# A change to a kernel

A Trainium2 kernel in Tile. Each change is traced through the code before it is run; then its result is given, and at the end why.

## The inputs

From the reference program:

~~~python
D_MODEL = 1024
BATCH = 1
SEQ = 512
DEPTH = 2
N_MIXERS = 2
N_GLA_LAYERS = (DEPTH + 1) // 2
N_ATTN_LAYERS = DEPTH // 2
GRID_W = 64
GLA_HEADS = 4
GLA_KEY_DIM = D_MODEL // 2
GLA_VAL_DIM = D_MODEL
GLA_DK = GLA_KEY_DIM // GLA_HEADS
GLA_DV = GLA_VAL_DIM // GLA_HEADS
GLA_GATE_RANK = 16
GLA_GATE_NORMALIZER = 16.0
GLA_CHUNK = 64
GLA_IN_DIM = 2 * GLA_KEY_DIM + 2 * GLA_VAL_DIM + 2 * GLA_GATE_RANK
ATTN_HEAD_DIM = 128
ATTN_Q_HEADS = D_MODEL // ATTN_HEAD_DIM
ATTN_KV_HEADS = 2
ATTN_GROUP = ATTN_Q_HEADS // ATTN_KV_HEADS
ATTN_QKV_DIM = (ATTN_Q_HEADS + 2 * ATTN_KV_HEADS) * ATTN_HEAD_DIM
QUERY_BLOCK = 128
ROPE_THETA = 10000.0
ROPE_PAIRS_PER_AXIS = ATTN_HEAD_DIM // 4
D_FF = 2816
CONV_WIDTH = 3
NORM_EPS = 1e-6
kernel_name = 'hybrid_gla_gqa2drope_convffn_encoder'
_drawn_inputs = setup_inputs
def setup_inputs(seed: int = 0) -> dict:
    key = jax.random.key(seed)
    ks = jax.random.split(key, 20)
    nrm = lambda k, shape, s: jax.random.normal(k, shape, jnp.float32) * s
    NG, NA = N_GLA_LAYERS, N_ATTN_LAYERS
    return {
        'x': nrm(ks[0], (BATCH, SEQ, D_MODEL), 1.0),
        'norm_mix': 1.0 + nrm(ks[1], (DEPTH, D_MODEL), 0.01),
        'norm_ffn': 1.0 + nrm(ks[2], (DEPTH, D_MODEL), 0.01),
        'gla_w_in': nrm(ks[3], (NG, D_MODEL, GLA_IN_DIM), D_MODEL ** -0.5),
        'gla_w_gate_up_f': nrm(ks[4], (NG, GLA_GATE_RANK, GLA_KEY_DIM), GLA_GATE_RANK ** -0.5),
        'gla_b_gate_f': nrm(ks[5], (NG, GLA_KEY_DIM), 0.1),
        'gla_w_gate_up_b': nrm(ks[6], (NG, GLA_GATE_RANK, GLA_KEY_DIM), GLA_GATE_RANK ** -0.5),
        'gla_b_gate_b': nrm(ks[7], (NG, GLA_KEY_DIM), 0.1),
        'gla_norm': 1.0 + nrm(ks[8], (NG, GLA_DV), 0.01),
        'gla_w_out': nrm(ks[9], (NG, GLA_VAL_DIM, D_MODEL), GLA_VAL_DIM ** -0.5),
        'attn_w_qkv': nrm(ks[10], (NA, D_MODEL, ATTN_QKV_DIM), D_MODEL ** -0.5),
        'attn_q_norm': 1.0 + nrm(ks[11], (NA, ATTN_HEAD_DIM), 0.01),
        'attn_k_norm': 1.0 + nrm(ks[12], (NA, ATTN_HEAD_DIM), 0.01),
        'attn_w_out': nrm(ks[13], (NA, ATTN_Q_HEADS * ATTN_HEAD_DIM, D_MODEL),
                          (ATTN_Q_HEADS * ATTN_HEAD_DIM) ** -0.5),
        'ffn_w_up': nrm(ks[14], (DEPTH, D_MODEL, 2 * D_FF), D_MODEL ** -0.5),
        'ffn_w_conv': nrm(ks[15], (DEPTH, CONV_WIDTH, 2 * D_FF), CONV_WIDTH ** -0.5),
        'ffn_b_conv': nrm(ks[16], (DEPTH, 2 * D_FF), 0.01),
        'ffn_w_down': nrm(ks[17], (DEPTH, D_FF, D_MODEL), D_FF ** -0.5),
    }
def setup_inputs(seed=0):
    import zlib
    import numpy as np
    out = dict(_drawn_inputs(seed))
    spreads = {}
    factors = {'norm_mix': 4.313,
     'norm_ffn': 5.795,
     'gla_b_gate_f': 2.853,
     'gla_b_gate_b': 2.903,
     'gla_norm': 8.0,
     'attn_q_norm': 38.552,
     'attn_k_norm': 45.035,
     'ffn_b_conv': 16.48}
    for name, (base, spread) in spreads.items():
        noise = np.random.default_rng([zlib.crc32(name.encode()), seed]).standard_normal(out[name].shape)
        drawn = base * np.exp(spread * noise) if base else spread * noise
        out[name] = __import__('jax').numpy.asarray(drawn.astype(out[name].dtype))
    for name, factor in factors.items():
        out[name] = (out[name] * factor).astype(out[name].dtype)
    return out
~~~

## The kernel

This version passes the check below. Parts that the changes do not touch are left out, as marked.

~~~python
import collections
from contextlib import ExitStack
import concourse.bass as bass
from concourse import mybir
from concourse._compat import with_exitstack
from concourse.masks import make_identity, make_lower_triangular
F32 = mybir.dt.float32
F32R = mybir.dt.float32r
U8 = mybir.dt.uint8
AF = mybir.ActivationFunctionType
ALU = mybir.AluOpType
P = 128
S = 512
D = 1024
KC = D // P
NT = S // P
EPS = 1e-6
GH, DK, DV = 4, 128, 256
CHUNK = 64
QH, HD = 8, 128
DFF = 2816
FC = DFF // P
SEG_BANKS = (("acc", "acc", "pt", "pt"), ("s", "s", "acc", "acc"), ("acc", "pt", "pt", "s"), ("s", "acc", "acc", "acc"))
GATE_STEPS, GATE_LAG = (0, 2, 5, 7, 10, 12, 15, 17), 2
LAGS = (4, 6)
Q_STEPS = {1: (0, (4,) * 4), 2: (4, (3, 3, 2, 2, 2, 2, 2)), 3: (11, (2,) * 8)}
Q_READY = {1: (4, (3, 3, 2, 1, 1, 0, 1)), 2: (11, (3, 2, 2, 1, 1, 1, 0, 1)), 3: (19, (3, 2, 2, 1, 1, 1, 0, 1))}
O_STEPS = (22, 23, 25, 27, 29, 31, 32, 33, 34, 35, 36, 37)
PC_NORM = 0
PC_BG = PC_NORM + 32
PC_QK = PC_BG + 8
PC_N = PC_QK + 4
@with_exitstack
def hybrid_encoder_kernel(
    ctx: ExitStack,
# ... lines 36 to 42 left out
    scan_mask: bass.AP,
    w_vg: bass.AP,
    w_r: bass.AP,
    w_kq: bass.AP,
# ... lines 47 to 53 left out
):
    nc = tc.nc
    pe, act, dve, pool, sync = nc.tensor, nc.scalar, nc.vector, nc.gpsimd, nc.sync
    mm = pe.matmul
    cp = ctx.enter_context(tc.tile_pool(name="cp", bufs=1))
    sp = ctx.enter_context(tc.tile_pool(name="sp", bufs=1))
    pp = ctx.enter_context(tc.tile_pool(name="pp", bufs=1, space=bass.MemoryType.PSUM))
    uid = [0]
    def nm(s):
        uid[0] += 1
        return f"{s}{uid[0]}"
    PS = {"acc": 3, "s": 2, "pt": 2, "po": 1}
    def bank(tag, n):
        return pp.tile([P, S], F32, tag=tag, bufs=PS[tag], name=nm(n))
    def pair(tag, bufs, dt, n):
        return sp.tile([P, 2 * S], dt, tag=tag, bufs=bufs, name=nm(n))
    def big(dt, n):
        return pair("g", 22, dt, n)
    def tmp(tag, n, w=S):
        return sp.tile([P, w], F32, tag=tag, bufs={"u": 4, "t": 6, "sq": 3}[tag], name=nm(n))
    def tiny(w, n, tag="tiny"):
        return sp.tile([P, 8], F32, tag=tag, bufs={"tiny": 36, "tiny2": 4}[tag], name=nm(n))[:, :w]
    x = [cp.tile([P, S], F32, name=f"x{c}") for c in range(KC)]
    prm = cp.tile([P, PC_N], F32, name="prm")
    class Weights:
        def __init__(self):
            self.todo, self.made, self.raw, self.by_dma, self.pending = [], {}, {}, [], []
        def add(self, src):
            for i in range(src.shape[0]):
                self.todo += [(src, i, 0), (src, i, 1)]
        def make(self, key):
            src, i, h = key
            if h == 0 and (id(src), i) not in self.raw:
                t = sp.tile([P, 4 * S], F32, tag="raw", bufs=2, name=nm("raw"))
                sync.dma_start(t, src[i])
                self.raw[id(src), i] = t
            r = self.raw[id(src), i][:, h * 2 * S : (h + 1) * 2 * S]
            hi, lo = pair("wh", 3, F32R, "wh"), pair("wl", 3, F32R, "wl")
            if any(src is a and i < n for a, n in self.by_dma):
                act.activation(hi, r, AF.Copy)
                act.activation(lo, r, AF.Copy, scale=-1.0)
                self.pending.append((lo, r))
            else:
                self.split(hi, lo, r, 2 if src is w_vg and i < 2 else 1, src is w_vg and i == 0 and h == 0)
            self.made[id(src), i, h] = (hi, lo)
        def flush(self):
            for lo, r in self.pending:
                pool.dma_start(lo.bitcast(F32), r, accum_op=ALU.add)
            self.pending = []
        def split(self, hi, lo, r, pieces, first):
            n = 2 * S // pieces
            for q in range(pieces):
                sl = slice(q * n, (q + 1) * n)
                if first and q == 0:
                    dve.tensor_copy(hi[:, sl], r[:, sl])
                else:
                    act.activation(hi[:, sl], r[:, sl], AF.Copy)
                dve.tensor_tensor(lo[:, sl], r[:, sl], hi[:, sl].bitcast(F32), ALU.subtract)
        def half(self, src, n):
            key = (id(src), n // 2, n % 2)
            self.flush()
            while key not in self.made:
                self.make(self.todo.pop(0))
            if self.todo:
                self.make(self.todo.pop(0))
            return self.made.pop(key)
    W = Weights()
    up = [w_up[i] for i in range(2)]
    down = [w_down[i] for i in range(2)]
    for a in (w_vg, w_kq, w_gout, up[0], down[0]):
        W.add(a)
    qk_order = [w_akq[i : i + 1] for i in range(w_akq.shape[0])]
    for a in qk_order[:2] + [w_av] + qk_order[2:] + [w_aout, up[1], down[1]]:
        W.add(a)
    W.by_dma += [(a, 1) for a in qk_order + [w_av]] + [(w_aout, 2)]
    act.dma_start(prm, par)
    raw = [sp.tile([P, 4 * S], F32, tag="raw", bufs=2, name=f"first{i}") for i in range(2)]
    for c in range(KC):
        sync.dma_start(x[c], xT[c * P : (c + 1) * P, :])
        r = slice((c % 4) * S, (c % 4 + 1) * S)
        sync.dma_start(raw[c // 4][:, r], w_vg[c // 4, :, r])
        W.raw[id(w_vg), c // 4] = raw[c // 4]
    eye = tmp("sq", "eye")[:, :P]
    make_identity(nc, eye)
    identr = cp.tile([P, P], F32R, name="ident")
    dve.tensor_copy(identr, eye)
    ident = identr.bitcast(F32)
    two = tmp("u", "two")
    dve.memset(two[:, :P], 2.0 ** -5)
    dve.memset(two[:, P : 2 * P], -(2.0 ** -6))
    warm = bank("po", "warm")
    for i in range(8):
        mm(warm[:, :P], two[:, :P], two[:, P : 2 * P], start=i == 0, stop=i == 7)
    halfneg = cp.tile([P, 8], F32, name="halfneg")
    dve.tensor_copy(halfneg, warm[:, :8])
    ones = cp.tile([P, 1], F32, name="ones")
    dve.memset(ones, 1.0 / D)
    bd = cp.tile([P, 2], F32, name="bd")
    dve.memset(bd, 0.0)
    dve.memset(bd[0:64, 0:1], 1.0 / HD)
    dve.memset(bd[64:128, 1:2], 1.0 / HD)
    def rsqrt_eps(src, w, n, scale=None, tag="tiny"):
        t = tiny(w, n, tag)
        if scale is None:
            dve.tensor_scalar(t, src, EPS, None, ALU.add)
        else:
            dve.tensor_scalar(t, src, scale, EPS, ALU.mult, ALU.add)
        r = tiny(w, n, tag)
        pool.tensor_tensor(r, t, halfneg[:, :w], ALU.pow)
        return r
    def bcast_rows(cols):
        ps = bank("po", "bc")
        for j in range(NT):
            pe.transpose(ps[:, j * P : (j + 1) * P], cols[j], ident)
        return ps
    class Norm:
        def __init__(self, idx):
            self.idx = idx
            self.ss = None
            self.hl = [None] * KC
            self.done = 0
        def chunk(self, c, late=False):
            self.high(c)
            self.low(c)
            if not late:
                self.square(c)
        def weight(self, c):
            return prm[:, PC_NORM + self.idx * KC + c : PC_NORM + self.idx * KC + c + 1]
        def high(self, c):
            t = pair("xhl", 8, F32R, "xhl")
            act.activation(t[:, :S], x[c], AF.Copy, scale=self.weight(c))
            self.hl[c] = (t[:, :S], t[:, S:])
        def low(self, c):
            hi, lo = self.hl[c]
            dve.scalar_tensor_tensor(lo, x[c], self.weight(c), hi.bitcast(F32), ALU.mult, ALU.subtract)
        def square(self, c):
            q = tmp("sq", "sq")
            act.activation(q, x[c], AF.Square)
            if self.ss is None:
                self.ss = q
            else:
                dve.tensor_tensor(self.ss, self.ss, q, ALU.add)
            self.done += 1
        def tokens(self):
            assert self.done == KC
            ps = bank("po", "ms")
            for j in range(NT):
                mm(ps[:, j : j + 1], self.ss[:, j * P : (j + 1) * P], ones, start=True, stop=True)
            self.ms = ps[:, :NT]
            r = rsqrt_eps(self.ms, NT, "rtok")
            self.rtok = cp.tile([P, NT], F32, name=nm("rtok"))
            dve.tensor_copy(self.rtok, r)
        def rows(self):
            b = bcast_rows([self.rtok[:, j : j + 1].to_broadcast([P, P]) for j in range(NT)])
            self.R = sp.tile([P, S], F32, tag="R", bufs=1, name=nm("R"))
            dve.tensor_copy(self.R, b)
    def mm3(ps, wh, wl, mh, ml, start, stop):
        mm(ps, wh, mh, start=start, stop=False)
        mm(ps, wh, ml, start=False, stop=False)
        mm(ps, wl, mh, start=False, stop=stop)
    def feature_steps(wh, wl, hl, ps):
        for k in range(KC):
            sl = slice(k * P, (k + 1) * P)
            mm3(ps, wh[:, sl], wl[:, sl], *hl[k], k == 0, k == KC - 1)
            if k == 2:
                W.flush()
            yield
    def feature_tile(*a):
        for _ in feature_steps(*a):
            pass
    def token_steps(src, i0, hl, ps, width, per_half):
        for hf in range(KC // per_half):
            wh, wl = W.half(src, i0 + hf)
# ... lines 227 to 239 left out
    def token_tiles(*a):
        for _ in token_steps(*a):
            pass
    def out_steps(src, hl, nxt):
        pss, ws = {}, {}
        def part(ng, ks):
            if ng not in pss:
                pss[ng] = [bank("s" if ng % 2 else "acc", "op") for _ in range(2)]
            for k in ks:
                hf, kk = divmod(k, 4)
                if (ng, hf) not in ws:
                    ws[ng, hf] = W.half(src, ng * 2 + hf)
                wh, wl = ws[ng, hf]
                for i, (wt, mv) in enumerate(((wh, hl[k][0]), (wh, hl[k][1]), (wl, hl[k][0]))):
                    for n in range(2):
                        sl = slice((kk * 2 + n) * P, (kk * 2 + n + 1) * P)
                        mm(pss[ng][n], wt[:, sl], mv, start=k == 0 and i == 0, stop=k == KC - 1 and i == 2)
                W.flush()
                yield
        def end(ng):
            for n in range(2):
                c = ng * 2 + n
                dve.tensor_tensor(x[c], x[c], pss[ng][n], ALU.add)
                nxt.chunk(c)
        yield from part(0, range(6))
        yield from part(1, range(6))
        for ng in range(2):
            yield from part(ng, (6, 7))
            end(ng)
        for ng in (2, 3):
            yield from part(ng, range(KC))
            end(ng)
    def gla(norm, nxt):
# ... lines 273 to 281 left out
        g = [big(F32, "g") for _ in range(NT)]
        def seg(i, between=None):
            ps = [bank(tag, "vg") for tag in SEG_BANKS[i]]
            for n, _ in enumerate(token_steps(w_vg, i * 4, norm.hl, ps, S, 2)):
                if between is not None:
                    between(n)
            return ps
        def seg_out(ps, dst, h):
            for j in range(NT):
                o = dst[j][:, h * S : (h + 1) * S]
                r = norm.rtok[:, j : j + 1]
                dve.tensor_scalar(o, ps[j], r, None, ALU.mult)
        ps = seg(0)
# ... lines 295 to 300 left out
        smask = cp.tile([P, P], U8, name="smask")
# ... lines 302 to 304 left out
        cw = cp.tile([P, 2 * 2 * FC * 4], F32, name="cw")
        rraw = sp.tile([P, KC * 32], F32, tag="sq", bufs=3, name="rraw")
# ... lines 307 to 309 left out
        rw4 = rw.rearrange("p (k o c) -> p k o c", k=KC, o=4)
        act.activation(rw4[:, :, 0:3, :], rv.to_broadcast([P, KC, 3, 32]), AF.Copy)
        dve.tensor_tensor(rw4[:, :, 3:4, :], rv, rw4[:, :, 0:1, :].bitcast(F32), ALU.subtract)
        graw = sp.tile([P, 4 * S], F32, tag="raw", bufs=2, name="graw")
        for i in range(4):
            sync.dma_start(graw[i * 32 : (i + 1) * 32, : 2 * S], w_gate)
        gst = big(F32R, "gst")
        act.activation(gst, graw[:, : 2 * S], AF.Copy)
        pool.tensor_tensor(gst[64:96, :], graw[64:96, : 2 * S], gst[64:96, :].bitcast(F32), ALU.subtract)
        rp = bank("acc", "rp")
        for k in range(KC):
            for i in range(2):
                mm(rp, rw[:, k * P : (k + 1) * P], norm.hl[k][i], start=k == 0 and i == 0, stop=k == KC - 1 and i == 1)
        norm.rows()
        rf = tmp("u", "rf")
        dve.tensor_tensor(rf, rp, norm.R, ALU.mult)
        rst = sp.tile([P, S], F32R, tag="u", bufs=4, name="rst")
        act.activation(rst, rf, AF.Copy)
        dve.tensor_tensor(rst[32:64, :], rf[32:64, :], rst[32:64, :].bitcast(F32), ALU.subtract)
        EK, FK = {}, {}
        act.preload_act_table_set("natural_log_exp_and_others")
        def gate(n):
            h, d = divmod(n, 2)
            z = bank("po", "z")
            col = (d * GH + h) * P
            mm(z, gst[:, col : col + P], rst, start=True, stop=True)
            b = prm[:, PC_BG + d * GH + h : PC_BG + d * GH + h + 1]
            a = tmp("u", "ga")
            act.activation(a, z, AF.Abs, bias=b)
            m = tmp("u", "gm")
            dve.tensor_scalar(m, z, b, 0.0, ALU.add, ALU.min)
            act.activation(a, a, AF.Exp, scale=-1.0)
            act.activation(a, a, AF.Ln, bias=1.0)
            pool.tensor_tensor(m, m, a, ALU.subtract)
# ... lines 344 to 364 left out
        gates = [gate(n) for n in range(2 * GH)]
        def beside(n):
            for lag in (GATE_LAG, 0):
                if n - lag in GATE_STEPS:
                    next(gates[GATE_STEPS.index(n - lag)], None)
# ... lines 370 to 412 left out
            def upper():
                dve.copy_predicated(at3, msk, banks[1].rearrange("p (s c) -> p s c", c=P))
# ... lines 415 to 460 left out
        def tail(h):
            for c in (2 * h, 2 * h + 1):
                tp = bank("pt", "tp")
                for s in range(NT):
                    pe.transpose(tp[:, s * P : (s + 1) * P], g[s][:, c * P : (c + 1) * P], ident)
                t = pair("xhl", 8, F32R, "oT")
                act.activation(t[:, :S], tp, AF.Copy)
                dve.tensor_tensor(t[:, S:], tp, t[:, :S].bitcast(F32), ALU.subtract)
                oh[c] = (t[:, :S], t[:, S:])
        kqt = proj(0)
        for j in range(NT):
            act.activation(g[j], g[j], AF.Silu)
            pool.tensor_tensor(g[j].rearrange("p (h c) -> p h c", c=DV), g[j].rearrange("p (h c) -> p h c", c=DV),
                               gnw.rearrange("p (o c) -> p o c", o=1).to_broadcast([P, GH, DV]), ALU.mult)
        for h in range(GH):
            nxtk = proj(h + 1) if h + 1 < GH else None
            core(h, kqt, (lambda: tail(h - 1)) if h else None)
            kqt = nxtk
        sync.dma_start(cw, conv)
        osteps = out_steps(w_gout, oh, nxt)
        for _ in range(12):
            next(osteps)
        tail(GH - 1)
        for _ in osteps:
            pass
        return cw
    def ffn(layer, norm, cw, nxt):
        hl = []
        for m in range(FC):
            res, pss = [], []
            for t in range(2):
                ps = bank("s" if t else "acc", "up")
                feature_tile(*W.half(up[layer], 2 * m + t), norm.hl, ps)
                pss.append(ps)
                if m == 0 and t == 0:
                    norm.tokens()
                elif m == 0:
                    norm.rows()
            for t in range(2):
                ps = pss[t]
                cc = ((layer * 2 + t) * FC + m) * 4
                w = lambda i: cw[:, cc + i : cc + i + 1]
                u = tmp("u", "u")
                dve.tensor_tensor(u, ps, norm.R, ALU.mult)
                y = tmp("t", "y")
                act.activation(y, u, AF.Identity, scale=w(1), bias=w(3))
                dve.scalar_tensor_tensor(y[:, 1:], u[:, : S - 1], w(0), y[:, 1:], ALU.mult, ALU.add)
                dve.scalar_tensor_tensor(y[:, : S - 1], u[:, 1:], w(2), y[:, : S - 1], ALU.mult, ALU.add)
                res.append(y)
            act.activation(res[1], res[1], AF.Silu)
            dve.tensor_tensor(res[0], res[0], res[1], ALU.mult)
            t = big(F32R, "gu")
            act.activation(t[:, :S], res[0], AF.Copy)
            dve.tensor_tensor(t[:, S:], res[0], t[:, :S].bitcast(F32), ALU.subtract)
            hl.append((t[:, :S], t[:, S:]))
        cur, last = None, []
        for c in range(KC):
            ps = bank("acc", "dn")
            for k in range(FC):
                u = c * FC + k
                if u % 8 == 0:
                    cur = W.half(down[layer], u // 8)
                sl = slice((u % 8) * P, (u % 8 + 1) * P)
                if nxt is None and c == KC - 1 and k >= FC - 2:
                    last.append((cur[0][:, sl], cur[1][:, sl], *hl[k]))
                    continue
                mm3(ps, cur[0][:, sl], cur[1][:, sl], *hl[k], k == 0, k == FC - 1)
            for cols in (slice(0, S // 2), slice(S // 2, S)):
                for i, (wh, wl, mh, ml) in enumerate(last):
                    mm3(ps[:, cols], wh, wl, mh[:, cols], ml[:, cols], False, cols.stop == S and i == len(last) - 1)
            if nxt is not None or c < KC - 1:
                dve.tensor_tensor(x[c], x[c], ps, ALU.add)
                if nxt is not None:
                    nxt.chunk(c)
                else:
                    sync.dma_start(out[c * P : (c + 1) * P, :], x[c])
            else:
                for sl, queue in ((slice(0, S // 2), sync), (slice(S // 2, S), act)):
                    dve.tensor_tensor(x[c][:, sl], x[c][:, sl], ps[:, sl], ALU.add)
                    queue.dma_start(out[c * P : (c + 1) * P, sl], x[c][:, sl])
    def attention(norm, nxt):
        act.preload_act_table_set("natural_log_exp_and_others")
        cs = big(F32, "rope")
        sync.dma_start(cs, rope)
        cos, sin = cs[:, :S], cs[:, S:]
        eps = cp.tile([P, 2 * NT], F32, name="eps")
        eps = {1.0: eps[:, :NT], float(HD): eps[:, NT:]}
        by_block = lambda a: a.rearrange("p (j o) -> p j o", o=1).to_broadcast([P, NT, 2])
        by_two = lambda a: a.rearrange("p (j e) -> p j e", e=2)
        def scale_tok(sq, by, keep):
            ps = bank("pt", "hs")
            for j in range(NT):
                mm(ps[:, 2 * j : 2 * j + 2], sq[:, j * P : (j + 1) * P], bd, start=True, stop=True)
            t = tiny(8, "hs", "tiny2")
            dve.scalar_tensor_tensor(by_two(t), by_two(ps[:, :8]), by, by_block(eps[by]), ALU.mult, ALU.add)
            o = cp.tile([P, 8], F32, name=nm(keep))
            pool.tensor_tensor(o, t, halfneg, ALU.pow)
            return o
        def roped(i, wcol, by, keep, tag="acc"):
# ... lines 560 to 570 left out
            def turned(n):
                dst, src, w, tab = rt[n]
                dve.scalar_tensor_tensor(dst, src, w, tab, ALU.mult, ALU.mult)
# ... lines 574 to 587 left out
            def head(e):
                r = slice(64 * e, 64 * e + 64)
                sub.tensor_tensor(res[e][0:64, :], t[0][r, :], t[1][r, :], ALU.subtract)
                pool.tensor_tensor(res[e][64:128, :], t[2][r, :], t[3][r, :], ALU.add)
                return res[e]
            return head, sc
        def split(y, tile_):
            act.activation(tile_[:, :S], y, AF.Copy)
            dve.tensor_tensor(tile_[:, S:], y, tile_[:, :S].bitcast(F32), ALU.subtract)
        def whole(gen):
            while True:
                try:
                    next(gen)
                except StopIteration as e:
                    return e.value
# ... lines 603 to 616 left out
        def qpair(i, tag="acc"):
            head, sc = yield from roped(1 + i, PC_QK, float(HD), "qsc", tag)
            for e in range(2):
                y = head(e)
                yield
                t = big(F32R, "q")
                split(y, t)
                heads[2 * i + e] = (t, sc, e)
                yield
        def run(gen, n):
            for _ in range(n):
                next(gen)
# ... lines 629 to 638 left out
        kk = whole(kg)
        run(qg, 2)
        ps = [bank("acc" if j < 2 else "pt", "av") for j in range(NT)]
# ... lines 642 to 656 left out
        def scores(h, j):
            qt, sc, e = heads[h]
            kt = kk[h // 4]
            js = slice(j * P, (j + 1) * P)
            s = bank("s", "s")
            mm3(s, qt[:, js], qt[:, S + j * P : S + (j + 1) * P], kt[:, :S], kt[:, S:], True, True)
            scj = sc[:, 2 * j + e : 2 * j + e + 1]
            mx, nb, sm, rc = (tiny(1, n) for n in ("mx", "nb", "sm", "rc"))
            dve.reduce_max(mx, s, axis=mybir.AxisListType.X)
            dve.tensor_scalar(nb, mx, scj, -1.0, ALU.mult, ALU.mult)
            p = tmp("t", "p")
            act.activation(p, s, AF.Exp, scale=scj, bias=nb, accum_out=sm)
            probs[h, j] = (p, sm, rc)
        def shares(h, j):
            p, sm, rc = probs[h, j]
            dve.reciprocal(rc, sm)
            dve.tensor_scalar(p, p, rc, None, ALU.mult)
            probs[h, j] = p
        def copy(h, j):
            t = sp.tile([P, S], F32R, tag="t", bufs=6, name=nm("pr"))
            act.dma_start(t.bitcast(F32), probs[h, j])
            probs[h, j] = t
        def turn(h, j):
            hf, i = divmod(j, 2)
            if i == 0:
                pts[h, hf] = tuple(big(F32R, n).rearrange("p (k q) -> p k q", q=256) for n in ("pth", "ptl"))
            ph3, pl3 = pts[h, hf]
            p = probs.pop((h, j))
            tp = bank("pt", "pt")
            for k in range(NT):
                pe.transpose(tp[:, k * P : (k + 1) * P].bitcast(F32R), p[:, k * P : (k + 1) * P], identr)
            isl = slice(i * P, (i + 1) * P)
            tp3 = tp.rearrange("p (k q) -> p k q", q=P)
            act.activation(ph3[:, :, isl], tp3, AF.Copy)
            dve.tensor_tensor(pl3[:, :, isl], tp3, ph3[:, :, isl].bitcast(F32), ALU.subtract)
        def mix(h, hf):
            ph3, pl3 = pts.pop((h, hf))
            vo = (h // 4) * HD
            if hf == 0:
                pos[h] = bank("po", "po")
            dst = pos[h][:, hf * 256 : (hf + 1) * 256]
            for k in range(NT):
                vsl = slice(k * 256 + vo, k * 256 + vo + HD)
                mm3(dst, vh[:, vsl], vl[:, vsl], ph3[:, k, :], pl3[:, k, :], k == 0, k == NT - 1)
            if hf == 1:
                t = big(F32R, "oT") if h < 4 else pair("xhl", 8, F32R, "oT")
                split(pos[h], t)
                oh[h] = (t[:, :S], t[:, S:])
# ... lines 705 to 715 left out
        for t in range(len(blocks) + LAG2):
            if t < len(blocks):
                scores(*blocks[t])
            if 1 <= t <= len(blocks):
                copy(*blocks[t - 1])
            for g in plan[t]:
                next(g, None)
            if LAG <= t < len(blocks) + LAG:
                turn(*blocks[t - LAG])
            if t < len(blocks):
                shares(*blocks[t])
            if t >= LAG2:
                h, j = blocks[t - LAG2]
                if j % 2 == 1:
                    mix(h, j // 2)
        whole(osteps)
    norms = [Norm(i) for i in range(4)]
    cw = gla(norms[0], norms[1])
    ffn(0, norms[1], cw, norms[2])
    attention(norms[2], norms[3])
    ffn(1, norms[3], cw, None)
def _layout(inputs):
    import numpy as np
    i = {k: np.asarray(v) for k, v in inputs.items()}
    con = np.ascontiguousarray
    a = {}
    a["xT"] = con(i["x"][0].T)
    fm = lambda w: w.reshape(-1, P).T
    q, k = i["attn_q_norm"][0], i["attn_k_norm"][0]
    dup = lambda w: np.concatenate([w, w])[:, None]
    a["par"] = con(np.concatenate(
        [fm(i["norm_mix"][0]), fm(i["norm_ffn"][0]), fm(i["norm_mix"][1]), fm(i["norm_ffn"][1]),
         fm(i["gla_b_gate_f"][0]), fm(i["gla_b_gate_b"][0]),
         dup(q[:64]), dup(q[64:]), dup(k[:64]), dup(k[64:])], axis=1))
    cv = np.concatenate([i["ffn_w_conv"], i["ffn_b_conv"][:, None, :]], axis=1)
    a["conv"] = con(cv.reshape(2, 4, 2 * FC, P).transpose(3, 0, 2, 1).reshape(P, -1))
    a["gla_norm"] = con(np.broadcast_to(i["gla_norm"][0], (P, DV)))
    wg = np.zeros((32, 1024), np.float32)
    wg[:16, :512] = i["gla_w_gate_up_f"][0]
    wg[16:, 512:] = i["gla_w_gate_up_b"][0]
    a["w_gate"] = wg
    inv = (10000.0 ** (-np.arange(32) / 32)).astype(np.float32)
    row = np.repeat(np.arange(8, dtype=np.float32), 64)
    col = np.tile(np.arange(64, dtype=np.float32), 8)
    ang = np.concatenate([row[:, None] * inv, col[:, None] * inv], axis=1).T.astype(np.float64)
    ang = np.concatenate([ang, ang])
    a["rope"] = con(np.concatenate([np.cos(ang), np.sin(ang)], axis=1).astype(np.float32))
    sm = np.ones((P, S + 1), np.float32)
    sm[:, ::CHUNK] = 0.0
    a["scan_mask"] = sm
    w = i["gla_w_in"][0]
    ks = lambda m: m.reshape(m.shape[0] // P, P, -1)
    vg = ks(w[:, 1024:3072]).reshape(2, 4, P, 4, S)
    a["w_vg"] = con(vg.transpose(3, 0, 2, 1, 4).reshape(8, P, 4 * S))
    a["w_r"] = con(ks(w[:, 3072:]).transpose(1, 0, 2).reshape(P, KC * 32))
    qk = ks(w[:, :1024]).reshape(KC, P, 2, GH, P)[:, :, ::-1]
    a["w_kq"] = con(qk.transpose(3, 1, 2, 0, 4).reshape(GH, P, 4 * S))
    def outw(m):
        return con(ks(m).reshape(KC, P, 4, 2, P).transpose(2, 1, 0, 3, 4).reshape(4, P, 4 * S))
    a["w_gout"] = outw(i["gla_w_out"][0])
    w = i["attn_w_qkv"][0]
    def halves(m):
        n = m.shape[1] // 256
        t = m.reshape(KC, P, n, 2, 2, 64)
        return t.transpose(2, 1, 4, 0, 3, 5).reshape(n, P, 4 * S)
    a["w_akq"] = con(np.concatenate([halves(w[:, 1024:1280]), halves(w[:, :1024])]))
    a["w_av"] = con(ks(w[:, 1280:]).transpose(1, 0, 2).reshape(1, P, 4 * S))
    a["w_aout"] = outw(i["attn_w_out"][0])
    up = i["ffn_w_up"].reshape(2, KC, P, 2, FC, P)
    a["w_up"] = con(up.transpose(0, 4, 2, 3, 1, 5).reshape(2, FC, P, 4 * S))
    dn = i["ffn_w_down"].reshape(2, FC, P, KC, P)
    dn = dn.transpose(0, 3, 1, 2, 4).reshape(2, KC * FC // 16, 16, P, P)
    a["w_down"] = con(dn.transpose(0, 1, 3, 2, 4).reshape(2, -1, P, 4 * S))
    return a
def kernel(**inputs):
    import numpy as _np
    import concourse.bacc as _bacc
    import concourse.tile as _tile
    from concourse import mybir as _mybir
    from concourse.bass_utils import run_bass_kernel_spmd as _run
    nc = _bacc.Bacc("TRN2", target_bir_lowering=False, num_devices=1)
    arrays, args = {}, {}
    for name, a in _layout(inputs).items():
        arrays[f"in_{name}_dram"] = a
        args[name] = nc.dram_tensor(f"in_{name}_dram", a.shape, _mybir.dt.from_np(a.dtype), kind="ExternalInput").ap()
    args["out"] = nc.dram_tensor("out_0_dram", (D, S), _mybir.dt.from_np(_np.dtype("float32")), kind="ExternalOutput").ap()
    with _tile.TileContext(nc) as tc:
        hybrid_encoder_kernel(tc, **args)
    r = _run(nc, [arrays], core_ids=[0])
    return _np.ascontiguousarray(r.results[0]["out_0_dram"].T)[None]
~~~

## The check

Each version is built for the chip and then run in the instruction-level simulator with its race detector on. The run must end, and the outputs must be finite and agree with the reference within bounds. A version can fail by a data race, a semaphore race, a deadlock, NaN or inf, wrong values, a read of memory that it has not written, or a refusal by the build. The simulator fills memory that was never written with NaN and refuses most reads of bytes that still belong to an earlier tile. Tile gives a tile its slot at its first write; tiles of one tag take their slots in the order in which the code first writes them, while other ready work may be reordered; a deadlock over slots is found when the kernel is built.

## Change 1, to the kernel above

~~~diff
--- before.py
+++ after.py
@@ -1,4 +1,5 @@
 import collections
+import contextlib
 from contextlib import ExitStack
 import concourse.bass as bass
 from concourse import mybir
@@ -26,6 +27,10 @@
 Q_STEPS = {1: (0, (4,) * 4), 2: (4, (3, 3, 2, 2, 2, 2, 2)), 3: (11, (2,) * 8)}
 Q_READY = {1: (4, (3, 3, 2, 1, 1, 0, 1)), 2: (11, (3, 2, 2, 1, 1, 1, 0, 1)), 3: (19, (3, 2, 2, 1, 1, 1, 0, 1))}
 O_STEPS = (22, 23, 25, 27, 29, 31, 32, 33, 34, 35, 36, 37)
+PLAIN = 4
+PARTS = (4, 4, 4, 4, 3, 3)
+TILES = {4: (2, 2, 2, 2), 3: (3, 3, 2)}
+AHEAD = 4
 PC_NORM = 0
 PC_BG = PC_NORM + 32
 PC_QK = PC_BG + 8
@@ -69,36 +74,87 @@
         return sp.tile([P, 2 * S], dt, tag=tag, bufs=bufs, name=nm(n))
     def big(dt, n):
         return pair("g", 22, dt, n)
-    def tmp(tag, n, w=S):
-        return sp.tile([P, w], F32, tag=tag, bufs={"u": 4, "t": 6, "sq": 3}[tag], name=nm(n))
+    stage = []
+    def tmp(tag, n, w=S, dt=F32):
+        pool_ = sp if tag == "sq" else stage[-1]
+        return pool_.tile([P, w], dt, tag=tag, bufs={"u": 4, "t": 6, "sq": 3}[tag], name=nm(n))
     def tiny(w, n, tag="tiny"):
         return sp.tile([P, 8], F32, tag=tag, bufs={"tiny": 36, "tiny2": 4}[tag], name=nm(n))[:, :w]
     x = [cp.tile([P, S], F32, name=f"x{c}") for c in range(KC)]
     prm = cp.tile([P, PC_N], F32, name="prm")
     class Weights:
         def __init__(self):
-            self.todo, self.made, self.raw, self.by_dma, self.pending = [], {}, {}, [], []
+            self.todo, self.made, self.raw, self.sums, self.by_dma, self.pending = [], {}, {}, {}, [], []
+            self.ahead = 1
         def add(self, src):
             for i in range(src.shape[0]):
                 self.todo += [(src, i, 0), (src, i, 1)]
         def make(self, key):
+            if isinstance(key[0], str):
+                getattr(self, key[0])(key)
+                return
             src, i, h = key
+            alone = any(src is a for a in down)
+            if alone:
+                first = src is down[0] and False
+                t = pair("xhl", 8, F32, "draw") if (i, h) != (0, 0) else big(F32, "draw")
+                sync.dma_start(t, src[i][:, h * 2 * S : (h + 1) * 2 * S])
+                self.convert(key, t, (i, h) == (0, 0), True)
+                return
             if h == 0 and (id(src), i) not in self.raw:
                 t = sp.tile([P, 4 * S], F32, tag="raw", bufs=2, name=nm("raw"))
                 sync.dma_start(t, src[i])
                 self.raw[id(src), i] = t
             r = self.raw[id(src), i][:, h * 2 * S : (h + 1) * 2 * S]
-            hi, lo = pair("wh", 3, F32R, "wh"), pair("wl", 3, F32R, "wl")
             if any(src is a and i < n for a, n in self.by_dma):
-                act.activation(hi, r, AF.Copy)
+                self.convert(key, r, False, True)
+            else:
+                hi, lo = pair("wh", 3, F32R, "wh"), pair("wl", 3, F32R, "wl")
+                self.split(hi, lo, r, 2 if src is w_vg and i < 2 else 1, src is w_vg and i == 0 and h == 0)
+                self.made[id(src), i, h] = (hi, lo)
+        def convert(self, key, r, spare, by_dma):
+            n = r.shape[1]
+            if spare:
+                hi, lo = (pair("xhl", 8, F32R, n_)[:, :n] for n_ in ("xwh", "xwl"))
+            else:
+                hi, lo = pair("wh", 3, F32R, "wh")[:, :n], pair("wl", 3, F32R, "wl")[:, :n]
+            act.activation(hi, r, AF.Copy)
+            if by_dma:
                 act.activation(lo, r, AF.Copy, scale=-1.0)
-                self.pending.append((lo, r))
+                self.pending.append((lo.bitcast(F32), r))
             else:
-                self.split(hi, lo, r, 2 if src is w_vg and i < 2 else 1, src is w_vg and i == 0 and h == 0)
-            self.made[id(src), i, h] = (hi, lo)
+                dve.tensor_tensor(lo, r, hi.bitcast(F32), ALU.subtract)
+            self.made[(id(key[0]),) + key[1:] if not isinstance(key[0], str) else key] = (hi, lo)
+        def load(self, key):
+            _, layer, m = key
+            src = up[layer][m]
+            r = sp.tile([P, 4 * S], F32, tag="raw", bufs=2, name=nm("raw"))
+            e = big(F32, "sum") if m <= PLAIN + 1 else pair("xhl", 8, F32, "sum")
+            sync.dma_start(r, src)
+            sync.dma_start(e[:, :S], src[:, 2 * S : 3 * S])
+            self.pending.append((e[:, :S], src[:, 3 * S :]))
+            self.pending.append((r[:, 2 * S : 3 * S], src[:, :S]))
+            self.raw[layer, m], self.sums[layer, m] = r, e
+        def rowA1(self, key):
+            _, layer, m = key
+            self.convert(key, self.raw[layer, m][:, : 2 * S], m > PLAIN, False)
+        def sum12(self, key):
+            _, layer, m = key
+            r, e = self.raw[layer, m], self.sums[layer, m]
+            dve.tensor_tensor(e[:, S:], e[:, :S], r[:, :S], ALU.add)
+            self.convert(key, e, m > PLAIN, False)
+        def sum43(self, key):
+            _, layer, m = key
+            r, e = self.raw[layer, m], self.sums[layer, m]
+            dve.tensor_tensor(r[:, S : 2 * S], r[:, S : 2 * S], e[:, S:], ALU.add)
+            self.convert(key, r[:, S : 3 * S], False, False)
+        def oneA22(self, key):
+            _, layer, m = key
+            self.convert(key, self.raw.pop((layer, m))[:, 3 * S :], m == PLAIN, False)
+            del self.sums[layer, m]
         def flush(self):
-            for lo, r in self.pending:
-                pool.dma_start(lo.bitcast(F32), r, accum_op=ALU.add)
+            for dst, src in self.pending:
+                pool.dma_start(dst, src, accum_op=ALU.add)
             self.pending = []
         def split(self, hi, lo, r, pieces, first):
             n = 2 * S // pieces
@@ -110,22 +166,50 @@
                     act.activation(hi[:, sl], r[:, sl], AF.Copy)
                 dve.tensor_tensor(lo[:, sl], r[:, sl], hi[:, sl].bitcast(F32), ALU.subtract)
         def half(self, src, n):
-            key = (id(src), n // 2, n % 2)
+            return self.get((id(src), n // 2, n % 2))
+        def get(self, key):
             self.flush()
             while key not in self.made:
                 self.make(self.todo.pop(0))
-            if self.todo:
+            while self.todo and len(self.made) <= self.ahead:
                 self.make(self.todo.pop(0))
             return self.made.pop(key)
     W = Weights()
     up = [w_up[i] for i in range(2)]
     down = [w_down[i] for i in range(2)]
-    for a in (w_vg, w_kq, w_gout, up[0], down[0]):
+    def part_tiles(p):
+        first = KC * sum(PARTS[:p])
+        return [(c, range(first + c * PARTS[p], first + (c + 1) * PARTS[p])) for c in range(KC)]
+    def part_keys(layer, tiles):
+        return [(down[layer], u // 16, u // 8 % 2) for _, us in tiles for u in us if u % 8 == 0]
+    def schedule():
+        beside, m = {}, 0
+        for p, n in enumerate(PARTS):
+            tiles = part_tiles(p - 1) if p else []
+            for share in TILES[n]:
+                beside[m], tiles, m = tiles[:share], tiles[share:], m + 1
+        return beside
+    BESIDE = schedule()
+    def add_ffn(layer):
+        for m in range(PLAIN):
+            if m == PLAIN - 1:
+                W.todo.append(("load", layer, PLAIN))
+            W.todo += [(up[layer], m, 0), (up[layer], m, 1)]
+        for m in range(PLAIN, FC):
+            if m + 1 < FC:
+                W.todo.append(("load", layer, m + 1))
+            W.todo += [(n, layer, m) for n in ("rowA1", "sum12", "sum43")]
+            W.todo += part_keys(layer, BESIDE[m])
+            W.todo.append(("oneA22", layer, m))
+        W.todo += part_keys(layer, part_tiles(len(PARTS) - 1))
+    for a in (w_vg, w_kq, w_gout):
         W.add(a)
+    add_ffn(0)
     qk_order = [w_akq[i : i + 1] for i in range(w_akq.shape[0])]
-    for a in qk_order[:2] + [w_av] + qk_order[2:] + [w_aout, up[1], down[1]]:
+    for a in qk_order[:2] + [w_av] + qk_order[2:] + [w_aout]:
         W.add(a)
-    W.by_dma += [(a, 1) for a in qk_order + [w_av]] + [(w_aout, 2)]
+    add_ffn(1)
+    W.by_dma += [(a, 1) for a in qk_order + [w_av]] + [(w_aout, 2)] + [(a, PLAIN) for a in up]
     act.dma_start(prm, par)
     raw = [sp.tile([P, 4 * S], F32, tag="raw", bufs=2, name=f"first{i}") for i in range(2)]
     for c in range(KC):
@@ -138,7 +222,7 @@
     identr = cp.tile([P, P], F32R, name="ident")
     dve.tensor_copy(identr, eye)
     ident = identr.bitcast(F32)
-    two = tmp("u", "two")
+    two = tmp("sq", "two")
     dve.memset(two[:, :P], 2.0 ** -5)
     dve.memset(two[:, P : 2 * P], -(2.0 ** -6))
     warm = bank("po", "warm")
@@ -323,7 +407,7 @@
         norm.rows()
         rf = tmp("u", "rf")
         dve.tensor_tensor(rf, rp, norm.R, ALU.mult)
-        rst = sp.tile([P, S], F32R, tag="u", bufs=4, name="rst")
+        rst = tmp("u", "rst", dt=F32R)
         act.activation(rst, rf, AF.Copy)
         dve.tensor_tensor(rst[32:64, :], rf[32:64, :], rst[32:64, :].bitcast(F32), ALU.subtract)
         EK, FK = {}, {}
@@ -477,6 +561,10 @@
             core(h, kqt, (lambda: tail(h - 1)) if h else None)
             kqt = nxtk
         sync.dma_start(cw, conv)
+        taps = cw.rearrange("p (l t m w) -> p l t m w", l=2, t=2, m=FC)
+        for l in range(2):
+            v_ = taps[:, l, 1, PLAIN:, 0:3]
+            dve.tensor_scalar(v_, v_, -1.0, None, ALU.mult)
         osteps = out_steps(w_gout, oh, nxt)
         for _ in range(12):
             next(osteps)
@@ -485,59 +573,167 @@
             pass
         return cw
     def ffn(layer, norm, cw, nxt):
-        hl = []
-        for m in range(FC):
-            res, pss = [], []
+        H = S // 2
+        wide = lambda n: stage[-1].tile([P, 2 * S], F32, tag="w4", bufs=4, name=nm(n))
+        hl, forms = [], {}
+        def build():
+            hs = []
+            for i in range(4):
+                t = big(F32, "h")
+                for e in range(2):
+                    c = 2 * i + e
+                    dve.scalar_tensor_tensor(t[:, e * S : (e + 1) * S], x[c], norm.weight(c), norm.R,
+                                             ALU.mult, ALU.mult)
+                    yield
+                hs.append(t.rearrange("p (c s) -> p c s", s=S))
+            q2 = (slice(0, 2), slice(2, 4))
+            blk = lambda i, j: [hs[2 * i + q][:, :, j * H : (j + 1) * H] for q in range(2)]
+            b11, b12, b21, b22 = blk(0, 0), blk(0, 1), blk(1, 0), blk(1, 1)
+            v4 = lambda t: t.rearrange("p (k s) -> p k s", s=H)
+            def pieces(name, srcs):
+                hi, lo = v4(big(F32R, "th")), v4(big(F32R, "tl"))
+                n = 4 // len(srcs)
+                for q, src in enumerate(srcs):
+                    sl = slice(q * n, (q + 1) * n)
+                    act.activation(hi[:, sl], src, AF.Copy)
+                    dve.tensor_tensor(lo[:, sl], src, hi[:, sl].bitcast(F32), ALU.subtract)
+                forms[name] = (hi, lo)
+            def combine(eng, dst, a, b, op):
+                for q in range(2):
+                    eng.tensor_tensor(dst[:, q2[q]], a[q], b[q], op)
+            halves = lambda t: [t[:, q] for q in q2]
+            pieces("B11", b11)
+            yield
+            t1, t2, t3 = (v4(big(F32, "ts")) for _ in range(3))
+            combine(dve, t1, b11, b12, ALU.subtract)
+            yield
+            combine(dve, t2, b22, halves(t1), ALU.add)
+            yield
+            pieces("T2", [t2])
+            yield
+            pieces("T1", [t1])
+            yield
+            combine(pool, t3, b22, b12, ALU.subtract)
+            combine(pool, t2, halves(t2), b21, ALU.subtract)
+            yield
+            pieces("B21", b21)
+            yield
+            pieces("B22", b22)
+            yield
+            pieces("T3", [t3])
+            yield
+            pieces("T4", [t2])
+            yield
+        building = build()
+        def gated(m, u):
+            y = wide("y")
+            for t in range(2):
+                cc = ((layer * 2 + t) * FC + m) * 4
+                w = lambda i: cw[:, cc + i : cc + i + 1]
+                ut, yt = u[:, t * S : (t + 1) * S], y[:, t * S : (t + 1) * S]
+                act.activation(yt, ut, AF.Identity, scale=w(1), bias=w(3))
+                dve.scalar_tensor_tensor(yt[:, 1:], ut[:, : S - 1], w(0), yt[:, 1:], ALU.mult, ALU.add)
+                dve.scalar_tensor_tensor(yt[:, : S - 1], ut[:, 1:], w(2), yt[:, : S - 1], ALU.mult, ALU.add)
+            act.activation(y[:, S:], y[:, S:], AF.Silu)
+            dve.tensor_tensor(y[:, :S], y[:, :S], y[:, S:], ALU.mult)
+            t = big(F32R, "gu")
+            act.activation(t[:, :S], y[:, :S], AF.Copy)
+            dve.tensor_tensor(t[:, S:], y[:, :S], t[:, :S].bitcast(F32), ALU.subtract)
+            hl.append((t[:, :S], t[:, S:]))
+        def plain(m):
+            u = wide("u")
             for t in range(2):
                 ps = bank("s" if t else "acc", "up")
                 feature_tile(*W.half(up[layer], 2 * m + t), norm.hl, ps)
-                pss.append(ps)
                 if m == 0 and t == 0:
                     norm.tokens()
                 elif m == 0:
                     norm.rows()
-            for t in range(2):
-                ps = pss[t]
-                cc = ((layer * 2 + t) * FC + m) * 4
-                w = lambda i: cw[:, cc + i : cc + i + 1]
-                u = tmp("u", "u")
-                dve.tensor_tensor(u, ps, norm.R, ALU.mult)
-                y = tmp("t", "y")
-                act.activation(y, u, AF.Identity, scale=w(1), bias=w(3))
-                dve.scalar_tensor_tensor(y[:, 1:], u[:, : S - 1], w(0), y[:, 1:], ALU.mult, ALU.add)
-                dve.scalar_tensor_tensor(y[:, : S - 1], u[:, 1:], w(2), y[:, : S - 1], ALU.mult, ALU.add)
-                res.append(y)
-            act.activation(res[1], res[1], AF.Silu)
-            dve.tensor_tensor(res[0], res[0], res[1], ALU.mult)
-            t = big(F32R, "gu")
-            act.activation(t[:, :S], res[0], AF.Copy)
-            dve.tensor_tensor(t[:, S:], res[0], t[:, :S].bitcast(F32), ALU.subtract)
-            hl.append((t[:, :S], t[:, S:]))
-        cur, last = None, []
-        for c in range(KC):
+                else:
+                    for _ in range(4 if m < PLAIN - 1 else 8):
+                        next(building, None)
+                if m == 0 and t == 1:
+                    dve.tensor_tensor(u[:, :S], first, norm.R, ALU.mult)
+                    dve.tensor_tensor(u[:, S:], ps, norm.R, ALU.mult)
+                elif m > 0:
+                    dve.tensor_tensor(u[:, t * S : (t + 1) * S], ps, norm.R, ALU.mult)
+                first = ps
+            gated(m, u)
+        def product(dst, pair_, at, form, start, stop):
+            hi, lo = forms[form]
+            for kk in range(4):
+                sl = slice((at + kk) * P, (at + kk + 1) * P)
+                for i, (w, b) in enumerate(((pair_[0], hi), (pair_[0], lo), (pair_[1], hi))):
+                    mm(dst, w[:, sl], b[:, kk], start=start and kk == 0 and i == 0,
+                       stop=stop and kk == 3 and i == 2, skip_group_check=True)
+        cur = [None]
+        def down_tile(p, c, us, last):
             ps = bank("acc", "dn")
-            for k in range(FC):
-                u = c * FC + k
+            k0 = sum(PARTS[:p])
+            late = []
+            for i, u in enumerate(us):
                 if u % 8 == 0:
-                    cur = W.half(down[layer], u // 8)
+                    cur[0] = W.half(down[layer], u // 8)
                 sl = slice((u % 8) * P, (u % 8 + 1) * P)
-                if nxt is None and c == KC - 1 and k >= FC - 2:
-                    last.append((cur[0][:, sl], cur[1][:, sl], *hl[k]))
+                if last and nxt is None and c == KC - 1 and i >= len(us) - 2:
+                    late.append((cur[0][0][:, sl], cur[0][1][:, sl], *hl[k0 + i]))
                     continue
-                mm3(ps, cur[0][:, sl], cur[1][:, sl], *hl[k], k == 0, k == FC - 1)
-            for cols in (slice(0, S // 2), slice(S // 2, S)):
-                for i, (wh, wl, mh, ml) in enumerate(last):
-                    mm3(ps[:, cols], wh, wl, mh[:, cols], ml[:, cols], False, cols.stop == S and i == len(last) - 1)
-            if nxt is not None or c < KC - 1:
-                dve.tensor_tensor(x[c], x[c], ps, ALU.add)
-                if nxt is not None:
-                    nxt.chunk(c)
-                else:
-                    sync.dma_start(out[c * P : (c + 1) * P, :], x[c])
-            else:
-                for sl, queue in ((slice(0, S // 2), sync), (slice(S // 2, S), act)):
+                mm3(ps, cur[0][0][:, sl], cur[0][1][:, sl], *hl[k0 + i], i == 0, i == len(us) - 1)
+            for cols in (slice(0, H), slice(H, S)):
+                for i, (wh, wl, mh, ml) in enumerate(late):
+                    mm3(ps[:, cols], wh, wl, mh[:, cols], ml[:, cols], False, cols.stop == S and i == len(late) - 1)
+            if late:
+                for sl, queue in ((slice(0, H), sync), (slice(H, S), act)):
                     dve.tensor_tensor(x[c][:, sl], x[c][:, sl], ps[:, sl], ALU.add)
                     queue.dma_start(out[c * P : (c + 1) * P, sl], x[c][:, sl])
+                return
+            dve.tensor_tensor(x[c], x[c], ps, ALU.add)
+            if last and nxt is not None:
+                nxt.chunk(c)
+            elif last:
+                sync.dma_start(out[c * P : (c + 1) * P, :], x[c])
+        def seven(m, part):
+            X = bank("s", "X")
+            a1 = W.get(("rowA1", layer, m))
+            product(X[:, :H], a1, 0, "B11", True, False)
+            s12 = W.get(("sum12", layer, m))
+            product(X[:, H:], s12, 4, "T2", False, True)
+            v = stage[-1].tile([P, H], F32, tag="v", bufs=2, name=nm("v"))
+            act.activation(v, X[:, :H], AF.Copy)
+            dve.tensor_tensor(v, v, X[:, H:], ALU.subtract)
+            Y = bank("pt", "Y")
+            product(Y[:, :H], s12, 0, "T1", True, False)
+            s43 = W.get(("sum43", layer, m))
+            product(Y[:, H:], s43, 4, "T3", False, False)
+            u = wide("u")
+            dve.tensor_tensor(u[:, 3 * H :], v, Y[:, :H], ALU.add)
+            dve.tensor_tensor(u[:, 3 * H :], u[:, 3 * H :], Y[:, H:], ALU.add)
+            for c, us in BESIDE[m]:
+                down_tile(part - 1, c, us, False)
+            product(X[:, :H], a1, 4, "B21", False, True)
+            act.activation(u[:, :H], X[:, :H], AF.Copy)
+            a22 = W.get(("oneA22", layer, m))
+            product(Y[:, H:], a22, 0, "T4", False, True)
+            product(Y[:, :H], s43, 0, "B22", False, True)
+            dve.tensor_tensor(u[:, H : 3 * H].rearrange("p (t s) -> p t s", s=H),
+                              v.rearrange("p (t s) -> p t s", t=1).to_broadcast([P, 2, H]),
+                              Y.rearrange("p (t s) -> p t s", s=H), ALU.add)
+            gated(m, u)
+        m = 0
+        for part, n in enumerate(PARTS):
+            for _ in range(n):
+                if m < PLAIN:
+                    plain(m)
+                    if m == PLAIN - 1:
+                        for _ in building:
+                            pass
+                        W.ahead = AHEAD
+                else:
+                    seven(m, part)
+                m += 1
+        W.ahead = 1
+        for c, us in part_tiles(len(PARTS) - 1):
+            down_tile(len(PARTS) - 1, c, us, True)
     def attention(norm, nxt):
         act.preload_act_table_set("natural_log_exp_and_others")
         cs = big(F32, "rope")
@@ -673,7 +869,7 @@
             dve.tensor_scalar(p, p, rc, None, ALU.mult)
             probs[h, j] = p
         def copy(h, j):
-            t = sp.tile([P, S], F32R, tag="t", bufs=6, name=nm("pr"))
+            t = tmp("t", "pr", dt=F32R)
             act.dma_start(t.bitcast(F32), probs[h, j])
             probs[h, j] = t
         def turn(h, j):
@@ -730,10 +926,20 @@
                     mix(h, j // 2)
         whole(osteps)
     norms = [Norm(i) for i in range(4)]
-    cw = gla(norms[0], norms[1])
-    ffn(0, norms[1], cw, norms[2])
-    attention(norms[2], norms[3])
-    ffn(1, norms[3], cw, None)
+    @contextlib.contextmanager
+    def staged(name):
+        with tc.tile_pool(name=name, bufs=1) as p:
+            stage.append(p)
+            yield
+            stage.pop()
+    with staged("gla"):
+        cw = gla(norms[0], norms[1])
+    with staged("ffn0"):
+        ffn(0, norms[1], cw, norms[2])
+    with staged("att"):
+        attention(norms[2], norms[3])
+    with staged("ffn1"):
+        ffn(1, norms[3], cw, None)
 def _layout(inputs):
     import numpy as np
     i = {k: np.asarray(v) for k, v in inputs.items()}
@@ -784,7 +990,9 @@
     up = i["ffn_w_up"].reshape(2, KC, P, 2, FC, P)
     a["w_up"] = con(up.transpose(0, 4, 2, 3, 1, 5).reshape(2, FC, P, 4 * S))
     dn = i["ffn_w_down"].reshape(2, FC, P, KC, P)
-    dn = dn.transpose(0, 3, 1, 2, 4).reshape(2, KC * FC // 16, 16, P, P)
+    ends = np.cumsum((0,) + PARTS)
+    dn = np.concatenate([dn[:, a:b].transpose(0, 3, 1, 2, 4).reshape(2, -1, P, P) for a, b in zip(ends, ends[1:])], axis=1)
+    dn = dn.reshape(2, KC * FC // 16, 16, P, P)
     a["w_down"] = con(dn.transpose(0, 1, 3, 2, 4).reshape(2, -1, P, 4 * S))
     return a
 def kernel(**inputs):
~~~

### Trace

1. Hunks in order.
 - Constants `PLAIN`, `PARTS`, `TILES`, `AHEAD`.
 - `tmp`: tags "u" and "t" move from `sp` to a pool in `stage[-1]`; "sq" stays.
 - `Weights`: string keys (`load`, `rowA1`, `sum12`, `sum43`, `oneA22`), `convert`, and a look-ahead count. Tags wh, wl, xhl, g, raw.
 - `schedule`, `add_ffn`: the order of `todo`.
 - `two` goes to "sq"; `rst` and `copy` go through `tmp`.
 - `cw`: the taps of t=1 are negated from m=4.
 - `ffn`: `build`, `plain`, `seven`, `down_tile`; banks s, pt, acc.
 - Four staged pools; new `w_down` order.

2. Algebra of `seven`. `w_up` is [t, k, out] per partition, so A11, A12, A21, A22 are r columns 0:S, S:2S, 2S:3S, 3S:4S.
 - After the accumulating DMAs, e[:, :S] = A21+A22 and r[:, 2S:3S] = A21+A11. `sum12` gives e[:, S:] = A21+A22+A11. `sum43` gives r[:, S:2S] = A12+A11+A21+A22.
 - The forms are T1 = B11−B12, T2 = B22−B12+B11, T3 = B22−B12, T4 = T2−B21.
 - v = A11B11 − (A11+A21+A22)T2. C12 = v + (A21+A22)T1 + S4·B22. Checking coefficients: A11B11 terms 1−1 = 0, plus A11(B12−B22) + A11B22 = A11B12; A12B22 remains; the A21 and A22 terms are −(B22−B12+B11) + (B11−B12) + B22 = 0. Correct.
 - C22 = v + P5 + P7. A21: −T2 + T1 + T3 = −B12; A22: −T2 + T1 = −B22; A11: B11−T2+T3 = 0. This is minus the true row.
 - C21 = v + P7 + A22T4. A21: −T2+T3 = −B11; A22: −T2+T4 = −B21; A11: 0. Also minus.
 - `v_ = taps[:, l, 1, PLAIN:, 0:3]` is negated and bias index 3 is not, so y is right for both t. The rearrangement agrees with `((layer * 2 + t) * FC + m) * 4`.

3. Does a shared PSUM bank lose a sum? X[:, :H] starts with start=True, which clears the bits of the whole bank (the Trainium skill's PSUM page). X[:, H:] then runs with start=False and overwrites. "B21" later adds to X[:, :H], whose bits are set and were not cleared since. Y goes the same way: T1 starts, T3 overwrites on cleared bits, T4 and B22 add. Both reads of P5 and P7 into `u[:, 3 * H :]` precede T4 and B22 in the code, and same-bank pairs of two engines are serialised. PE writes to one bank keep queue order. Reading mid-group is allowed, and `skip_group_check=True` is set. Closed.

4. Is a pending accumulating DMA flushed before its sum is read?
 - `load` 4 is made in the get of up[2] h1; `if k == 2: W.flush()` follows. `load` 5 is made in the get of up[3] h1 and flushed in that tile.
 - With ahead=4, the first get of m=4 makes sum12, sum43, key 0 and oneA22 of m=4 (5 entries), whose load was flushed. The next get makes load 6 and rowA1 5; the get after it flushes. From then each get adds one entry, so sum12 of m=6 is several gets later.
 - Down keys with `by_dma` are made gets ahead of use, and each `get` begins with `self.flush()`. At the last seven (m=21) made is k152, k160, k168, qk0; ahead=1 then drains it to qk0, flushed by k152's get.

5. Keys and order. Part 4 begins at 128 and part 5 at 152, of 8·22 = 176 units. `BESIDE[16]` is units 96..107 (keys 96, 104); m=17 is 108..119 (key 112), using `cur` from key 104 for 108..111. m=19 is 128..136, m=20 is 137..145, m=21 is 146..151 with no key. `todo` puts these keys between sum43 and oneA22, as consumed. `_layout` flattens each part as (c, k), matching `first + c * PARTS[p]`; the comprehension's `a` is local and leaves the dict alone.

6. Deadlock on wh (3)? At m=16: sum43, k96, k104 hold three and oneA22 is fourth. sum43 is read after a22 in Y, so it cannot free first. The slots come from a free pool, though, and k96 is last read at unit 103, before a22 is needed. At m=17, k104, sum43, k112; k104 ends at unit 111, then oneA22. At m=19 k128 frees; at m=20 k136 frees after 143; at m=21 k144, sum43, oneA22 fit. At m=4 rowA1, sum12, sum43 take three, while key 0 and oneA22 use xhl. No cycle.

7. xhl (8). First comes norm.hl, free after plain(3), which needs nothing from later xhl tiles. Then key 0 (2), oneA22 (2), e6, rowA1 (2), sum12 (2): the ninth waits for key 0 or norm tiles already used, not for itself. Worst later, m=16: e16, e17, rowA1 2, sum12 2, two draws = 8; e16 frees at sum43, whose wh slot precedes the draws. Closed.

8. g (22). Forms keep 14. Building peaks: at the T3 and T4 allocations, h (4) and t1 are releasable from earlier code, leaving gu 3, ten form tiles, t2, t3, e4, then four more = 20. e5, gu3, draw follow as t2, t3 free. In part 1, gu0..6 plus 14 is 21 and gu7 makes 22; gu0..3 are released by the down tiles of m=7, before gu8. It fits exactly.

9. raw (2): up[2], load 4, up[3], load 5. up[3] is freed after its two halves and their flushes; load 6 follows oneA22 of m=4. No wait on later work.

10. x is changed by down tiles from m=4; `build` reads x and R at m=1 and is exhausted by `for _ in building`. `norm.R` exists after m=0. Forms contain R, so `seven` rightly omits it.

11. Operands. Each DVE op has at most one PSUM input; GpSimd's `combine` and `pow` touch SBUF only; accumulating DMAs issue from GpSimd, as the Trainium skill's DMA page requires. All operands that the change adds start at partition 0. The operands of the weight matmuls in `ffn` are F32R on both sides.

12. Space: the staged pools need at most u 8 + t 12 = 20 KiB; ffn needs w4 16 + v 2 = 18. The old 20 KiB left `sp`, so there is no growth from printed lines. `two` is the only early "u" user and now takes "sq". Parts of core, gate, kpair, proj, roped and token_steps are left out; they rest unjudged.

13. Last tile: units 173..175, i=0 starts, the last two are late with start False, as intended.

14. Weighing: no step found a fault. The riskiest access is sum12's read of e after a deferred accumulating DMA, closed by `self.flush()` in `get`. Remaining risks are rounding through the extra sums under large attention norms, and slot order with g and wh exactly full. The forecast is that the version passes.

Verdict before the run: it passes the check (chance of passing: 77 in 100).

### Result

The version passed the check. It also gave the right result on a Trainium2 chip.

## Why change 1 passed

A near version deadlocked:

~~~text
DeadlockException: Deadlock detected!
Tile wh696_3552 (needed by I-3554, InstActivation from kernel.py::121) is waiting for a slot of tag 'wh' of pool 'sp' (bufs=3); all of that tag's slots are held by wh687_3518, wh689_3522, wh692_3528.
Tile wl697_3553 (needed by I-3555, InstActivation from kernel.py::123) is waiting for a slot of tag 'wl' of pool 'sp' (bufs=3); all of that tag's slots are held by wl688_3519, wl690_3523, wl693_3529.
Tile raw703_3566 (needed by I-3567, InstDMACopy from kernel.py::106) is waiting for a slot of tag 'raw' of pool 'sp' (bufs=2); all of that tag's slots are held by raw691_3526, raw698_3556.
[cut]
~~~

From that version to this one:

~~~diff
--- before.py
+++ after.py
@@ -172,7 +172,6 @@
             while key not in self.made:
                 self.make(self.todo.pop(0))
-            for _ in range(self.ahead):
-                if self.todo:
-                    self.make(self.todo.pop(0))
+            while self.todo and len(self.made) <= self.ahead:
+                self.make(self.todo.pop(0))
             return self.made.pop(key)
     W = Weights()
@@ -733,7 +732,7 @@
                     seven(m, part)
                 m += 1
+        W.ahead = 1
         for c, us in part_tiles(len(PARTS) - 1):
             down_tile(len(PARTS) - 1, c, us, True)
-        W.ahead = 1
     def attention(norm, nxt):
         act.preload_act_table_set("natural_log_exp_and_others")
@@ -992,5 +991,7 @@
     a["w_up"] = con(up.transpose(0, 4, 2, 3, 1, 5).reshape(2, FC, P, 4 * S))
     dn = i["ffn_w_down"].reshape(2, FC, P, KC, P)
-    dn = dn.transpose(0, 3, 1, 2, 4).reshape(2, KC * FC // 16, 16, P, P)
+    ends = np.cumsum((0,) + PARTS)
+    dn = np.concatenate([dn[:, a:b].transpose(0, 3, 1, 2, 4).reshape(2, -1, P, P) for a, b in zip(ends, ends[1:])], axis=1)
+    dn = dn.reshape(2, KC * FC // 16, 16, P, P)
     a["w_down"] = con(dn.transpose(0, 1, 3, 2, 4).reshape(2, -1, P, 4 * S))
     return a
~~~

The easiest place to break is slot order. Several kinds of converted weights share three `wh` and three `wl` slots, while `raw`, `xhl` and `g` tiles are claimed by the same look-ahead. The line that keeps it right is `while self.todo and len(self.made) <= self.ahead:`. From the end of `plain`, at most four made entries remain after the pop. Once `W.ahead = 1` precedes the last part's down tiles, the four left over drain to one before any new entry is made.

The near version made `self.ahead` entries for each `get` and consumed one. From m=4 the surplus grew with every `get` while `todo` lasted, and the reset came only after the last down tiles.

Its message fits. `wh696_3552` and `wl697_3553` wait with all three slots of each tag held, and `raw703_3566` waits with both `raw` slots held. The two activations match `convert` with `by_dma`, and the copy matches `sync.dma_start(t, src[i])`. These are likely attention halves made too early. The message is cut, so the full cycle is not shown.

The rule that a tile waits for a slot of its tag comes from the message; the bound comes from the code. The `w_down` reorder concerns values and does not bear on the deadlock.

The trace in hindsight. Steps 4 and 6 decided it. Step 4's counts hold on recount: five made entries at the first `get` of m=4, then one added per `get`, and after the last `get` of m=21 the entries k152, k160, k168 and qk0. Those counts use the bounded loop that the near version lacked, though the trace never named the bound as the protection. Step 6's three-slot sequences agree with the key order of step 5. The pass settles step 14's doubts about rounding and about full `g` and `wh` tags, for this check's inputs; the given chip run was also right. Step 12 left partly unprinted functions unjudged, so its space conclusion rested on printed lines alone.

To carry over. When a kernel gains look-ahead that claims slots of several tags, check whether it is bounded by what is outstanding or by a fixed number per request. Check also that the depth drops before the stage ends.
